# A change to a kernel

A Trainium2 kernel in raw Bass. Each change is traced through the code before it is run; then its result is given, and at the end why.

## The inputs

From the reference program:

~~~python
D_MODEL = 1024
BATCH = 1
SEQ = 256
DEPTH = 2
MLA_HEADS = 8
MLA_NOPE = 64
MLA_ROPE = 32
MLA_QK = MLA_NOPE + MLA_ROPE
MLA_V = 64
MLA_Q_RANK = 384
MLA_KV_RANK = 256
ROPE_BASE = 10000.0
Q_BLOCK = 128
GLA_HEADS = 4
GLA_DK = 64
GLA_DV = 128
GLA_GATE_RANK = 16
GLA_TAU = 16.0
GLA_CHUNK = 64
S5_CH = 512
S5_GROUP = 16
S5_GROUPS = S5_CH // S5_GROUP
S5_STATE = 64
S5_DT_MIN = 0.001
S5_DT_MAX = 0.1
N_BRANCH = 3
BRANCH_W = 512
D_FF = 4 * D_MODEL
EPS = 1e-6
IN_SIZES = (MLA_Q_RANK, MLA_KV_RANK, MLA_ROPE,
            GLA_HEADS * GLA_DK, GLA_HEADS * GLA_DK, GLA_HEADS * GLA_DV, GLA_GATE_RANK, GLA_HEADS * GLA_DV,
            S5_CH,
            N_BRANCH * D_MODEL)
D_IN = sum(IN_SIZES)
DEPTH_2 = 1
HEAD_DIM = 64
HEADS_PER_GROUP = 8
DILATED_GROUPS = ((128, 1), (512, 4), (2048, 16))
N_GROUPS = len(DILATED_GROUPS)
N_ATTN_HEADS = N_GROUPS * HEADS_PER_GROUP
ATTN_W = N_ATTN_HEADS * HEAD_DIM
ATTN_OUT_W = HEADS_PER_GROUP * HEAD_DIM
BLOCK = 128
RMS_EPS = 1e-6
def setup_inputs(seed=0):
    out = dict(first_inputs(seed))
    for name, value in second_inputs(seed + 1).items():
        if name != "x":
            out[name + "_2"] = value
    return out
def setup_inputs(seed=0):
    import zlib
    import numpy as np
    out = dict(_drawn_inputs(seed))
    spreads = {}
    factors = {'mla_q_norm_g': 8.0,
     'mla_kv_norm_g': 8.0,
     'mla_q_head_g': 8.0,
     'mla_k_head_g': 8.0,
     'gla_b_gate': 2.752,
     'gla_out_g': 5.876,
     's5_lam_re': 64.0,
     's5_b_re': 3.423,
     's5_b_im': 3.375,
     's5_c_re': 3.444,
     's5_c_im': 3.448,
     's5_b_glu': 48.772,
     'gate_b': 8.0,
     'rel_bias_table_2': 8.005,
     'b_glu_2': 18.075,
     'b_dw_2': 9.731,
     'b_conv_ln_2': 18.719,
     'b_conv_out_2': 12.407,
     'g_post_ffn_2': 8.524,
     'g_pre_mix_2': 6.216,
     'g_conv_ln_2': 6.663,
     'g_post_mix_2': 7.252}
    for name, (base, spread) in spreads.items():
        noise = np.random.default_rng([zlib.crc32(name.encode()), seed]).standard_normal(out[name].shape)
        drawn = base * np.exp(spread * noise) if base else spread * noise
        out[name] = __import__('jax').numpy.asarray(drawn.astype(out[name].dtype))
    for name, factor in factors.items():
        out[name] = (out[name] * factor).astype(out[name].dtype)
    return out
~~~

## The kernel

This version passes the check below. Parts that the changes do not touch are left out, as marked.

~~~python
import numpy as np
P = 128
T = 256
NT = T // P
DM = 1024
KD = DM // P
DEPTH = 2
HEADS, NOPE, ROPE, VD = 8, 64, 32, 64
QK = NOPE + ROPE
QR, KVR = 384, 256
GH, GDK, GDV, GRANK, CHUNK = 4, 64, 128, 16, 64
S5C, S5G, S5I, S5N = 512, 32, 16, 64
SJ = S5G * S5N // P
FF = 4 * DM
EPS = 1e-6
# ... lines 16 to 31 left out
RING = 3
ROWS = {}
def _rows():
    at = 0
# ... lines 36 to 39 left out
        ROWS[name] = (at, n)
        at += n
    return at
N_ROWS = _rows()
def shape_constants():
    f = np.float32
    parts, where, at = [], {}, 0
    def add(name, a):
        nonlocal at
        full = np.zeros((P, a.shape[1]), f)
        full[:a.shape[0]] = a
        parts.append(full)
        where[name] = (at, a.shape[1])
# ... lines 53 to 58 stand in the diff
    add("keep", np.broadcast_to((np.arange(T) % CHUNK != 0).astype(f), (P, T)).copy())
    pos = np.arange(T, dtype=f)
    inv = (f(10000.0) ** (-np.arange(0, ROPE, 2, dtype=f) / f(ROPE))).astype(f)
    ang = (inv[:, None] * pos[None, :]).astype(f)
    cs = np.zeros((P, T), f)
    sn = np.zeros((P, T), f)
# ... lines 65 to 68 left out
    r = np.zeros((P, ROPE), f)
# ... lines 70 to 72 left out
        r[NOPE + m, h + m] = 1.0
    add("rope_rot", r)
# ... lines 75 to 85 stand in the diff
    def __call__(self, l, k):
        return self.per * l + k + self.base
# ... lines 88 to 113 left out
def build(nc, A, consts_dram, oneh_dram, where, out_dram, scratch):
# ... lines 115 to 121 left out
    A = dict(A, w_in_z=A["w_in"])
# ... lines 123 to 133 left out
    U_Z, U_GV, U_GG, U_UQ, U_UKV, U_QS, U_KS, U_GLU, U_FF = 0, 10, 12, 13, 17, 23, 28, 43, 45
# ... lines 135 to 139 left out
    NU = U_FF + NCH
    PG_BANKS = 3
    PGF = 2
    ctx = ExitStack()
    with ctx:
        def sb(name, shape, dt=f32, c=ctx):
# ... lines 146 to 148 left out
        def sig(name, per, base=0):
            return Signal(sem(name), per, base)
        xt = sb("xt", [P, NT, DM])
# ... lines 152 to 159 left out
        sq = sb("sq", [P, KD, T])
        cst = sb("cst", [P, consts_dram.shape[1]])
# ... lines 162 to 169 left out
        fr = sb("fr", [P, 2, 2, T])
        rows = sb("rows", [P, P])
        cols = sb("cols", [P, P])
        def C(name, p0=0, p1=P):
            at, n = where[name]
# ... lines 175 to 181 left out
        G = sb("G", [P, 3 * KD, T], c=first)
        y_hi = sb("y_hi", [P, 4, T], f32r, c=branch_in)
        y_lo = sb("y_lo", [P, 4, T], f32r, c=branch_in)
# ... lines 185 to 195 left out
        Bn = fr[:, 0, :, :].rearrange("p a (j i) -> p a j i", j=SJ)
        Cn = fr[:, 1, :, :].rearrange("p a (q n) -> p a q n", q=4)
# ... lines 198 to 228 left out
        ps = ctx.enter_context(nc.psum_tensor("ps", [P, 8 * 512], f32))
# ... lines 230 to 239 left out
        def pair(i):
            return bank(i).rearrange("p (a t) -> p a t", a=2)
        PG = [bank(i) for i in range(PG_BANKS)]
# ... lines 243 to 246 left out
        NP = KD // 2
        def piece(x, p):
            return x[:, 2 * p:2 * p + 2, :]
        def tok(x, i):
            return x[:, i // 2, 512 * (i % 2):512 * (i % 2) + 512]
# ... lines 252 to 255 left out
        def ps_piece(p):
            return PAall[:, 2 * T * p:2 * T * p + 2 * T].rearrange("p (a t) -> p a t", t=T)
        def ps_half(k, b):
            at = 2048 * (k - 1) + DM * b
# ... lines 260 to 262 left out
        loaded = [sem(f"loaded{i}") for i in range(RING)]
        def load_sem(l, i):
            return loaded[(NS * l + i) % RING]
        def load_count(l, i):
            return 16 * ((NS * l + i) // RING + 1)
# ... lines 268 to 270 left out
        evac = sig("evac", NU, 1)
        act_step = sig("act_step", STEPS_ACT)
# ... lines 273 to 280 stand in the diff
        norm_ln = sig("norm_ln", 8)
        norm_rs = sig("norm_rs", 4)
        dg_ok = sig("dg_ok", 4)
        ht_ps = sig("ht_ps", 2 * NP)
        tm_out = sig("tm_out", 6)
        mh_ok = sig("mh_ok", NP)
        ml_ok = sig("ml_ok", NP)
        hf_ok = sig("hf_ok", 2 * NP)
        hh_ok = sig("hh_ok", 2 * NP)
        hl_ok = sig("hl_ok", 2 * NP)
# ... lines 291 to 297 stand in the diff
        qk_rs = sig("qk_rs", 2)
        qk_n = sig("qk_n", 2)
# ... lines 300 to 312 left out
        yh_ok = sig("yh_ok", 2)
        yl_ok = sig("yl_ok", 2)
        mg_ok = sig("mg_ok", 3 * NP)
# ... lines 316 to 344 left out
        y_rd = sig("y_rd", 4)
        ge_in = sig("ge_in", 1)
# ... lines 347 to 353 stand in the diff
            return I_FF if c == 0 else I_FF + 4 * c - 2
        def down_at(c):
            return I_FF + 4 * c + (4 if c < NCH - 1 else 2)
        def col(name, i=0, p0=0, p1=P):
            at = ROWS[name][0] + i
            return cols[p0:p1, at:at + 1]
# ... lines 360 to 393 left out
        vec2_in = sig("vec2_in", 0)
# ... lines 395 to 426 left out
        post_ok = sig("post_ok", 0)
# ... lines 428 to 432 left out
        def col2(name, i=0):
            at = ROWS2[name][0] + i
# ... lines 435 to 444 left out
        S_AT, PT_AT = 2048, 3072
        def o2_ps(pr):
            return reverse(PY[:, 0:T].rearrange("p (n c) -> p n c", c=P))
        def norm_rows(act, A_, l, k, b, ready):
            n = 2 * (2 * k + b)
            c = [nt[:, 2 * n + i:2 * n + i + 1] for i in range(4)]
            act.wait_ge(*ready(2 * b))
            A_(tok(sqt, 2 * b), tok(xt, 2 * b), ACT.Square, accum_out=c[0]).then_inc(norm_sq.s, 1)
            act.wait_ge(norm_sq.s, norm_sq(l, n + 1))
            A_(c[1], c[0], ACT.Identity, scale=1.0 / DM, bias=C("eps")).then_inc(norm_ln.s, 1)
            act.wait_ge(*ready(2 * b + 1))
            A_(tok(sqt, 2 * b + 1), tok(xt, 2 * b + 1), ACT.Square, accum_out=c[2]).then_inc(norm_sq.s, 1)
            act.wait_ge(norm_sq.s, norm_sq(l, n + 2))
            act.wait_ge(norm_ln.s, norm_ln(l, n + 1))
            A_(c[3], c[2], ACT.Ln, scale=1.0 / DM, bias=c[1]).then_inc(norm_ln.s, 1)
            act.wait_ge(norm_ln.s, norm_ln(l, n + 2))
            A_(c[3], c[3], ACT.Exp, scale=-0.5).then_inc(norm_rs.s, 1)
            act.wait_ge(norm_rs.s, norm_rs(l, 2 * k + b + 1))
            A_(diag[b], C("ident"), ACT.Copy, scale=c[3]).then_inc(dg_ok.s, 1)
# ... lines 464 to 470 left out
        def norm_lo(dve, stt, l, gain_col, gain, at=0):
            for j in range(KD):
                if j % 2 == 0:
                    dve.wait_ge(hh_ok.s, hh_ok(l, at + j // 2 + 1))
# ... lines 475 to 487 left out
        def merged_hi(act, A_, l, at, p):
            act.wait_ge(hf_ok.s, hf_ok(l, at + p + 1))
            A_(piece(h_hi, p), ps_piece(p), ACT.Copy).then_inc(mh_ok.s, 1)
        def merged(dve, tt, stt, l, first_slab, g, other, at, factor):
            for p in range(NP + 1):
                if p < NP:
                    dve.wait_ge(used.s, used(l, first_slab + p + 1))
                    stt(ps_piece(p), piece(g, p), 1.0, ps_piece(p), ALU.add, ALU.mult).then_inc(mg_ok.s, 1)
                    dve.wait_ge(mg_ok.s, mg_ok(l, at + p + 1))
                    stt(ps_piece(p), ps_piece(p), factor, piece(other, p), ALU.mult, ALU.add).then_inc(hf_ok.s, 1)
                if p:
                    dve.wait_ge(mh_ok.s, mh_ok(l, p))
                    tt(piece(h_lo, p - 1), ps_piece(p - 1), piece(h_hi, p - 1), ALU.subtract).then_inc(ml_ok.s, 1)
        def down(MM, l, w, f, k, first_k, last_k, blocks=(0, 1)):
            by_rows(MM, l, w, f_hi[f], f_lo[f], k, first_k, last_k, ps_tok, blocks)
        def by_rows(MM, l, w, f_h, f_l, k, first_k, last_k, out, blocks=(0, 1)):
# ... lines 504 to 512 left out
                              start=first_k and n == 0, stop=last_k and n == 2, skip_group_check=True)
                    if last_k and n == 2 and 2 * b + h < 3:
                        last.then_inc(tm_out.s, 1)
# ... lines 516 to 534 stand in the diff
                sp.dma_start(tabl[33 * g:33 * g + 32, :], oneh_dram[33 * g:33 * g + 32, 384:408]).then_inc(tab_z.s, 16)
            for g in range(3):
                sp.dma_start(tabl[33 * g + 32:33 * g + 33, :], oneh_dram[33 * g + 32:33 * g + 33, 384:408])\
                    .then_inc(tab_in.s, 16)
            sp.dma_start(wdw, A["w_dw_2"][0]).then_inc(tab_in.s, 16)
        def second_bias(sp):
            for g in range(3):
                sp.dma_start(tabl[33 * g:33 * g + 32, 8 * g:8 * g + 8],
                             A["rel_bias_table_2"][:, 8 * g:8 * g + 8]).then_inc(tab_in.s, 16)
# ... lines 544 to 547 left out
        def sp_second(sp):
            for i in range(N2):
# ... lines 550 to 557 left out
                src = A[w + "_2"][0, r0:r0 + kt * P, c0:c0 + n].rearrange("(k p) n -> p k n", p=P)
                sp.dma_start(slab2(i, raw), src).then_inc(load_sem(L, i), 16)
                if i == J_CO:
                    sp.wait_ge(conv_ok.s, 1)
                    for r, name in enumerate(("g_post_mix_2", "g_post_ffn_2")):
                        spread = bass.AP(A[name].tensor, 0, [[0, P], [1, DM]])
# ... lines 564 to 573 stand in the diff
                if not is_split2(SL2[i]):
                    continue
                pool.wait_ge(hi_done.s, hi_done(L, SPN2[i + 1]))
                pool.wait_ge(used.s, used(L, i - RING + 1))
                nc.gpsimd.tensor_tensor(out=w_lo[(NS * L + i) % RING][:, 0:kt * n], in0=raw[(NS * L + i) % RING][:, 0:kt * n],
                                        in1=w_hi[(NS * L + i) % RING][:, 0:kt * n], op=ALU.subtract).then_inc(lo_done.s, 1)
        def act_second(act):
# ... lines 581 to 583 left out
            def link(ins):
                step[0] += 1
                ins.then_inc(step2_a.s, 1)
                act.wait_ge(step2_a.s, step[0])
            def prep(upto):
                while ready[0] < min(upto, N2):
                    i = ready[0]
                    ready[0] += 1
                    if not is_split2(SL2[i]):
                        continue
                    _, _, kt, _, n = SL2[i]
                    act.wait_ge(load_sem(L, i), load_count(L, i))
                    act.wait_ge(used.s, used(L, i - RING + 1))
                    A_(w_hi[(NS * L + i) % RING][:, 0:kt * n], raw[(NS * L + i) % RING][:, 0:kt * n], ACT.Copy).then_inc(hi_done.s, 1)
            def evacuate(u, last, writes):
                prep(last + RING)
                act.wait_ge(used.s, used(L, last + 1))
                for n, (o, i, f, kw) in enumerate(writes):
                    ins = A_(o, i, f, **kw)
                    if n == len(writes) - 1:
                        ins.then_inc(evac.s, 1)
            def rms(src, n, dst, eps="eps"):
                act.preload_act_table_set("natural_log_exp_and_others")
                link(A_(dst, src, ACT.Ln, scale=1.0 / n, bias=C(eps)))
                return A_(dst, dst, ACT.Exp, scale=-0.5)
            def pre_norm(k):
                for b in range(NT):
# ... lines 611 to 619 stand in the diff
                    if j % 2:
                        ins.then_inc(hh_ok.s, 1)
            def post_norm(k, slab):
                act.preload_act_table_set("natural_log_exp_and_others")
                for b in range(NT):
# ... lines 625 to 645 left out
            for r, (V0, J0, dst) in enumerate(((V_Q, J_Q, q2), (V_K, J_K, k2))):
                for u in range(6):
                    src = PG[(V0 + u) % 3].rearrange("p (n c) -> p n c", c=P)
# ... lines 649 to 657 left out
            A_(rs[:, T:2 * T], PY[:, 0:T], ACT.Copy, scale=1.0 / DM).then_inc(mu_ok.s, 1)
            act.wait_ge(xc_ok.s, 1)
            A_(sq[:, :, :], CA[:, :, :], ACT.Square).then_inc(lsq_ok.s, 1)
# ... lines 661 to 666 left out
            def take_pair(pr):
                act.wait_ge(pv2_ps.s, pr + 1)
                A_(o2_hi[:, pr, :].rearrange("p (n c) -> p n c", c=P), o2_ps(pr), ACT.Copy).then_inc(o2_ok.s, 1)
# ... lines 670 to 672 left out
            for n in range(16):
# ... lines 674 to 677 left out
                A_(PT2[n % 2][:, 0:w], ps[:, PT_AT:PT_AT + w], ACT.Copy).then_inc(pt2_ok.s, 1)
# ... lines 679 to 726 left out
            def link(ins):
                step[0] += 1
                ins.then_inc(step2_d.s, 1)
                dve.wait_ge(step2_d.s, step[0])
            def tt(out, a, b, op):
                return V.tensor_tensor(out=out, in0=a, in1=b, op=op)
            def stt(out, a, s, b, op0, op1):
                return V.scalar_tensor_tensor(out=out, in0=a, scalar=s, in1=b, op0=op0, op1=op1)
# ... lines 735 to 841 left out
        def pe_second(pe):
            MM = nc.tensor.matmul
            ones = C("ones")
# ... lines 845 to 900 left out
            def scores(n):
# ... lines 902 to 906 left out
                for g in range(3):
                    t = (8 * g + h) // 2
                    at = S_AT + w * g
# ... lines 910 to 915 left out
            pe.wait_ge(evac.s, evac(L, V_V + 6))
            scores(0)
            pe.wait_ge(lsq_ok.s, 1)
            sums(sq, KD, PY[:, 0:T]).then_inc(ln_ps.s, 1)
# ... lines 920 to 953 left out
            pe.wait_ge(evac.s, evac(L, V_FF))
# ... lines 955 to 973 left out
        def y_take(dve, l, g, stt):
            dve.wait_ge(y_ps.s, y_ps(l, 2 * g + 2))
            stt(sq[:, g, :], Z[:, Z_SU + g, :], col("s5_d", g), PY[:, 0:T], ALU.mult, ALU.add)\
                .then_inc(y_rd.s, 1)
# ... lines 978 to 1002 stand in the diff
                def load(i):
                    w, r0, kt, c0, n = SLABS[i]
                    src = A[w][one, r0:r0 + kt * P, c0:c0 + n].rearrange("o (k p) n -> (o p) k n", p=P)
                    if i == 2:
                        sp.wait_ge(x_end.s, x_end(l, 0))
                    j = i - RING
                    if j < 0:
                        sp.wait_ge(lo_done.s, lo_done(l - 1, SPN[NS + j + 1]) if l else 1)
                    elif is_split(SLABS[j]):
                        sp.wait_ge(lo_done.s, lo_done(l, SPN[j + 1]))
# ... lines 1013 to 1030 stand in the diff
                            vectors(l + 1)
                        else:
                            second_vectors(sp)
                    if i == I_FF + 12 and l == DEPTH - 1:
# ... lines 1035 to 1046 left out
        def _(pool):
            for l in range(DEPTH):
                for i in range(NS):
# ... lines 1050 to 1053 left out
                    pool.wait_ge(used.s, used(l, i - RING + 1 if l else max(i - RING + 1, 0)))
# ... lines 1055 to 1059 left out
        def _(act):
            step = [0]
            def link(ins, l):
                step[0] += 1
                ins.then_inc(act_step.s, 1)
                act.wait_ge(act_step.s, act_step(l, step[0]))
            A_ = nc.scalar.activation
            act.preload_act_table_set("natural_log_exp_and_others")
            act.wait_ge(consts_in.s, 16)
            for l in range(DEPTH):
                step[0] = 0
                ready = [0]
                def prep(upto):
                    while ready[0] < min(upto, NS):
                        i = ready[0]
                        ready[0] += 1
                        if not is_split(SLABS[i]):
                            continue
                        _, _, kt, _, n = SLABS[i]
                        act.wait_ge(load_sem(l, i), load_count(l, i))
                        act.wait_ge(used.s, used(l, i - RING + 1 if l else max(i - RING + 1, 0)))
                        A_(w_hi[(NS * l + i) % RING][:, 0:kt * n], raw[(NS * l + i) % RING][:, 0:kt * n], ACT.Copy)\
                            .then_inc(hi_done.s, 1)
                def evacuate(u, last, writes):
                    prep(last + RING)
                    act.wait_ge(used.s, used(l, last + 1))
                    for n, (o, i, f, kw) in enumerate(writes):
                        ins = A_(o, i, f, **kw)
# ... lines 1088 to 1096 stand in the diff
                        if j % 2:
# ... lines 1098 to 1105 stand in the diff
                act.wait_ge(cols_ok.s, cols_ok(l, 1))
                h_rounded(0, "norm1_g", 2)
                for u in range(10):
                    n = 2 if u < 9 else 1
                    if u == Z_KPE // 2:
                        wr = [(Z[:, Z_KPE - 1, :], PG[u % PGF][:, 0:T], ACT.Copy, {}),
                              (Z[0:QK, Z_KPE, :], PG[u % PGF][0:QK, T:2 * T], ACT.Copy, {})]
                    else:
                        wr = [(Z[:, 2 * u:2 * u + n, :], PG[u % PGF][:, 0:n * T], ACT.Copy, {})]
                    evacuate(U_Z + u, min(2 * u + 1, 18), wr)
                    if u == 4:
# ... lines 1117 to 1122 stand in the diff
                        A_(SP(P_X2), SS(S_LRE), ACT.Square)
                        at = ROWS["s5_lam_im"][0]
                        A_(SS(S_X3), cols[:, at:at + SJ], ACT.Square)
# ... lines 1126 to 1131 left out
                    if u == 5:
                        act.wait_ge(mat_in.s, mat_in(l, mat_in.per))
                        for r, m in enumerate(("pair", "npair")):
                            for g in range(2):
                                at = where[m][0] + g
                                ins = A_(CC[:, r, :, g, :], Cn[:, r, :, :], ACT.Copy, scale=cst[:, at:at + 1])
                        ins.then_inc(cc_ok.s, 1)
                    if u == 8:
                        act.wait_ge(evac.s, evac(l, 5))
# ... lines 1141 to 1150 left out
                for r, dst in enumerate((BT, CT)):
                    act.wait_ge(bc_ps.s, bc_ps(l, r + 1))
                    src = ps[:, 2048:3072]
                    A_(dst[:, :, :, :].rearrange("p r q n -> p (r q n)"), src, ACT.Copy).then_inc(bc_T.s, 1)
# ... lines 1155 to 1167 left out
                ins.then_inc(evac.s, 1)
                act.wait_ge(evac.s, evac(l, U_GG + 1))
                link(A_(e1[:, :, :], e1[:, :, :], ACT.Exp, scale=-1.0), l)
                A_(e1[:, :, :], e1[:, :, :], ACT.Ln, bias=C("one")).then_inc(gg_ex.s, 1)
# ... lines 1172 to 1183 left out
                def head_rms(k, dst, U):
                    for b in range(4):
                        act.wait_ge(qk_ss.s, qk_ss(l, 4 * k + b + 1))
                        A_(dst[0:QK, 2 * b:2 * b + 2, :].rearrange("p h t -> p (h t)"), PG[(U + b) % PGF][0:QK, :],
                           ACT.Ln, scale=1.0 / QK, bias=C("eps", 0, QK)).then_inc(evac.s, 1)
# ... lines 1189 to 1191 left out
                for s in range(2):
                    for i in range(2):
# ... lines 1194 to 1198 left out
                        A_(ksq[0:NOPE, h:h + 2, :], b, ACT.Square).then_inc(evac.s, 1)
# ... lines 1200 to 1204 left out
                A_(keT.rearrange("p b a c -> p (b a c)"), PO, ACT.Copy).then_inc(keT_ok.s, 1)
                head_rms(1, ksq, U_KS)
                gate(1)
                A_(rr, Z[:, Z_GR:Z_GR + 4, :], ACT.Tanh, scale=0.5).then_inc(gates_t.s, 1)
# ... lines 1209 to 1211 left out
                A_(sq[:, 4:8, :].rearrange("p a t -> p (a t)"), ps[:, 3072:4096], ACT.Square).then_inc(gs_sq.s, 1)
                gate(3)
                for b in range(2):
                    act.wait_ge(gs_ss.s, gs_ss(l, b + 1))
                    A_(o[:, 2 * b:2 * b + 2, :].rearrange("p a t -> p (a t)"), PO,
                       ACT.Ln, scale=1.0 / GDV, bias=C("eps")).then_inc(gs_rd.s, 1)
# ... lines 1218 to 1220 left out
                act.wait_ge(evac.s, evac(l, gate_use(3) + 1))
# ... lines 1222 to 1232 left out
                def take_pair(pr):
                    act.wait_ge(pv_ps.s, pv_ps(l, pr + 1))
                    A_(o_hi[:, pr, :], PO[:, 0:T], ACT.Copy).then_inc(o_pair.s, 1)
                exps(0)
                for n in range(8):
# ... lines 1238 to 1245 left out
                    A_(PTs[n % 2][:, 0:w], PA[3][:, 0:w], ACT.Copy).then_inc(pt_ok.s, 1)
                    if n == 0:
                        act.wait_ge(evac.s, evac(l, gate_use(5) + 1))
                        A_(G[:, KD:KD + 4, :], G[:, KD:KD + 4, :], ACT.Tanh, scale=0.5).then_inc(gates_t.s, 1)
# ... lines 1250 to 1253 left out
                        exps(n + 1)
                take_pair(3)
# ... lines 1256 to 1268 stand in the diff
                    prep(I_OUT + p + 1)
                prep(I_FF)
                for b in range(NT):
                    norm_rows(act, A_, l, 1, b, lambda i: (x_mid.s, x_mid(l, i + 1)))
                    prep(I_FF + 1)
# ... lines 1274 to 1283 left out
        def _(dve):
# ... lines 1285 to 1287 left out
            def link(ins):
                step[0] += 1
                ins.then_inc(dve_step.s, 1)
                dve.wait_ge(dve_step.s, dve_step(lay[0], step[0]))
            def tt(out, a, b, op):
                return V.tensor_tensor(out=out, in0=a, in1=b, op=op)
            def stt(out, a, s, b, op0, op1):
# ... lines 1295 to 1301 stand in the diff
            for l in range(DEPTH):
                step[0] = 0
# ... lines 1304 to 1308 left out
                V.tensor_copy(dtr[:, 2:2 + P].rearrange("j (g n) -> j g n", g=2),
                              dtr[:, 0:2].unsqueeze(2).to_broadcast([SJ, 2, 64])).then_inc(dt_b.s, 1)
                dve.wait_ge(vec_T.s, vec_T(l, 1))
                V.tensor_copy(cols[:, 0:N_ROWS], PY[:, 0:N_ROWS]).then_inc(cols_ok.s, 1)
                V.tensor_copy(SP(P_DT), PY[:, P:P + SJ])
                a = ROWS["gate_b"][0]
                V.tensor_scalar(cols[:, N_ROWS:N_ROWS + 24], PY[:, a:a + 24], 0.5, None, ALU.mult)
                V.tensor_scalar(nb[:, 0:2], PY[:, ROWS["gla_b_gate"][0]:ROWS["gla_b_gate"][0] + 2],
                                -1.0, None, ALU.mult)
                link(V.tensor_scalar(nb[:, 2:6], PY[:, ROWS["s5_b_glu"][0]:ROWS["s5_b_glu"][0] + 4],
# ... lines 1319 to 1324 stand in the diff
                link(V.tensor_scalar(SS(S_LRE), cols[:, a:a + SJ], -1e-4, None, ALU.min))
                mul(SP(P_LR), SS(S_LRE), SP(P_DT))
                mul(SP(P_TH), lim, SP(P_DT))
                link(V.tensor_scalar(SP(P_X0), SP(P_TH), float(1 / (2 * np.pi)), None, ALU.mult))
# ... lines 1329 to 1355 left out
                dve.wait_ge(mat_in.s, mat_in(l, mat_in.per))
# ... lines 1357 to 1370 left out
                for k in range(8):
                    if k == 7:
# ... lines 1373 to 1377 left out
                        ins.then_inc(of_ok.s, 1)
# ... lines 1379 to 1485 left out
                for n in (1, 2):
                    src = d1 if n == 1 else d0[:, 1, :, :]
# ... lines 1488 to 1515 left out
                stt(rr, sq[:, 4:8, :], 0.5, rr, ALU.mult, ALU.mult).then_inc(of_ok.s, 1)
# ... lines 1517 to 1541 left out
                y_, g_ = sq[:, 0:4, :], sq[:, 4:8, :]
                for n in range(8):
# ... lines 1544 to 1547 left out
                    if n == 6:
                        link(V.tensor_scalar(g_, g_, 0.044715, 1.0, ALU.mult, ALU.add))
                        tt(g_, g_, y_, ALU.mult).then_inc(ge_in.s, 1)
# ... lines 1551 to 1562 left out
                    if n == 7:
                        dve.wait_ge(ge_th.s, ge_th(l, 1))
                        stt(y_, g_, 1.0, y_, ALU.add, ALU.mult).then_inc(of_ok.s, 1)
                pair_lo(3)
                gA, gB, gC = (G[:, KD * k:KD * k + KD, :] for k in range(3))
                dve.wait_ge(gates_t.s, gates_t(l, 2))
                for p in range(NP):
# ... lines 1570 to 1587 stand in the diff
                        dve.wait_ge(tm_out.s, tm_out(l, i + 1))
                    else:
                        dve.wait_ge(used.s, used(l, I_OUT + KD))
                    stt(tok(xt, i), ps_out(i), 0.5, tok(xt, i), ALU.mult, ALU.add).then_inc(x_mid.s, 1)
                norm_lo(dve, stt, l, col, "norm2_g", NP)
                for c in range(NCH):
                    f = fr[:, c % 2, :, :]
                    dve.wait_ge(evac.s, evac(l, U_FF + c + 1))
# ... lines 1596 to 1603 left out
                    if l == DEPTH - 1 and c == C_TAB + 1:
                        dve.wait_ge(cols2_ps.s, 1)
                        V.tensor_copy(cols[:, 0:N_ROWS2], PY[:, 256:256 + N_ROWS2]).then_inc(cols2_ok.s, 1)
# ... lines 1607 to 1612 left out
                for i in range(4):
# ... lines 1614 to 1617 left out
                    tt(tok(xt, i), ps_tok(i), tok(xt, i), ALU.add).then_inc(x_end.s, 1)
# ... lines 1619 to 1621 left out
        def _(pe):
# ... lines 1623 to 1633 left out
            def product32(l, i, out, c0, n, x, x0=0, fresh=None):
                w = slab_w(l, i, raw)
                kt = SLABS[i][2]
                for k in range(kt):
                    if fresh is not None and k % 2 == 0:
                        pe.wait_ge(hf_ok.s, hf_ok(l, NP * fresh + k // 2 + 1))
                    last = MM(out, w[:, k, c0:c0 + n], x[:, x0 + k, :], start=k == 0, stop=k == kt - 1)
                return last
            def free(l, u):
                pe.wait_ge(evac.s, evac(l, max(u - PGF + 1, 0)))
            def product(l, i, out, c0, n, x_hi, x_lo, x0=0, fresh=None):
                wh, wl = slab_w(l, i, w_hi), slab_w(l, i, w_lo)
                kt = SLABS[i][2]
                for k in range(kt):
                    if fresh is not None and k % 2 == 0:
                        pe.wait_ge(hl_ok.s, hl_ok(l, NP * fresh + k // 2 + 1))
# ... lines 1650 to 1662 left out
            pe.wait_ge(consts_in.s, 16)
            for l in range(DEPTH):
                ones = C("ones")
# ... lines 1666 to 1669 left out
                def gates(lo, hi):
                    for i in range(lo, hi):
# ... lines 1672 to 1675 left out
                        product32(l, I_GATE + i, pair(u % PGF)[:, i % 2, :], 0, P, hN).then_inc(used.s, 1)
                x_to_h(pe, l, 0, 0)
                pe.wait_ge(vec_in.s, vec_in(l, vec_in.per))
                pe.wait_ge(dt_b.s, dt_b(l, 1))
                nc.tensor.transpose(PY[:, 0:N_ROWS], rows[0:N_ROWS, :], C("ident", 0, N_ROWS)[:, 0:N_ROWS])
# ... lines 1681 to 1686 stand in the diff
                    if t % 2 == 0:
                        free(l, U_Z + t // 2)
                    out = pair((U_Z + t // 2) % PGF)[0:n, t % 2, :]
                    product(l, i, out, 0, n, h_hi, h_lo, fresh=None if t else 0).then_inc(used.s, 1)
                    if t == 11:
                        pe.wait_ge(hf_ok.s, hf_ok(l, NP))
                        pe.wait_ge(lat_sq.s, lat_sq(l, 1))
                        sums(sq, 3, PA[0][:, 0:T])
                        sums(sq[:, 3:5, :], 2, PA[0][:, T:2 * T]).then_inc(lat_ss.s, 1)
# ... lines 1696 to 1708 left out
                def branch(first_slab, x_hi, x_lo, taken):
                    for s in range(4):
                        pe.wait_ge(mg_ok.s, mg_ok(l, taken + s + 1))
# ... lines 1712 to 1723 left out
                pe.wait_ge(of_ok.s, of_ok(l, 1))
# ... lines 1725 to 1935 left out
                pe.wait_ge(of_ok.s, of_ok(l, 3))
# ... lines 1937 to 1947 left out
                pe.wait_ge(evac.s, evac(l, U_FF))
# ... lines 1949 to 1960 left out
                for c in range(NCH):
                    if l == DEPTH - 1 and c == C_TAB:
                        pe.wait_ge(tab_in.s, 16 * 8)
# ... lines 1964 to 1970 stand in the diff
                        nc.tensor.transpose(PY[:, 256:256 + N_ROWS2], rows[0:N_ROWS2, :],
                                            C("ident", 0, N_ROWS2)[:, 0:N_ROWS2]).then_inc(cols2_ps.s, 1)
# ... lines 1973 to 1975 left out
                    for blocks in (((0, 1),) if c < NCH - 1 else ((0,), (1,))):
                        for k in range(2):
# ... lines 1978 to 1984 stand in the diff
ROWS2 = {}
def _rows2():
    at = 0
    for name, n in (("g_pre_mix", 8), ("b_glu", 16), ("b_dw", 8), ("g_conv_ln", 8), ("b_conv_ln", 8),
                    ("b_conv_out", 8), ("g_post_mix", 8), ("g_pre_ffn", 8), ("g_post_ffn", 8)):
        ROWS2[name] = (at, n)
        at += n
    return at
N_ROWS2 = _rows2()
# ... lines 1994 to 2032 left out
def kernel(**inputs):
# ... lines 2034 to 2036 left out
    from concourse.bass_utils import run_bass_kernel_spmd as _run
    nc = _bacc.Bacc("TRN2", target_bir_lowering=False, num_devices=1)
    f32 = _mybir.dt.float32
# ... lines 2040 to 2046 stand in the diff
    out = nc.dram_tensor("out_dram", (1, T, DM), f32, kind="ExternalOutput").ap()
    arrays["distance_table_dram"] = distance_table()
    oneh = nc.dram_tensor("distance_table_dram", (99, 408), f32, kind="ExternalInput").ap()
    scratch = nc.dram_tensor("bias_rows_dram", (24, 384), f32, kind="Internal").ap()
    build(nc, A, consts, oneh, where, out, scratch)
    r = _run(nc, [arrays], core_ids=[0])
    return r.results[0]["out_dram"]
~~~

## The check

Each version is built for the chip and then run in the instruction-level simulator with its race detector on. The run must end, and the outputs must be finite and agree with the reference within bounds. A version can fail by a data race, a semaphore race, a deadlock, NaN or inf, wrong values, a read of memory that it has not written, or a refusal by the build. The simulator fills memory that was never written with NaN and refuses most reads of bytes that still belong to an earlier tile.

## Change 1, to the kernel above

~~~diff
--- before.py
+++ after.py
@@ -53,6 +53,9 @@
         at += a.shape[1]
     i = np.arange(P)
     add("ident", np.eye(P, dtype=f))
+    add("one", np.ones((P, 1), f))
+    add("eps", np.full((P, 1), EPS, f))
+    add("halfpi", np.full((P, 1), np.pi / 2, f))
     add("ones", np.ones((P, P), f))
     add("causal", np.where(i[None, :] <= i[:, None], f(BIG), f(-BIG)).astype(f))
     add("chunk_causal", ((i[:, None] // CHUNK == i[None, :] // CHUNK) & (i[:, None] <= i[None, :])).astype(f))
@@ -75,11 +78,20 @@
     g = (i // S5I) % 2
     add("pair", np.stack([g == 0, g == 1], 1).astype(f))
     add("npair", -np.stack([g == 0, g == 1], 1).astype(f))
-    add("one", np.ones((P, 1), f))
-    add("eps", np.full((P, 1), EPS, f))
-    add("halfpi", np.full((P, 1), np.pi / 2, f))
     second_constants(add)
     return np.concatenate(parts, 1), where
+def packed_vectors(inputs):
+    v = np.zeros((DEPTH, N_ROWS, P), np.float32)
+    for name, (at, n) in ROWS.items():
+        a = np.asarray(inputs[name]).reshape(DEPTH, n, -1)
+        v[:, at:at + n, :a.shape[2]] = a
+    return v
+def packed_matrices(inputs):
+    b = [np.asarray(inputs[k]).reshape(DEPTH, SJ, 2, S5N, S5I).transpose(0, 2, 3, 1, 4).reshape(DEPTH, P, 2 * P)
+         for k in ("s5_b_re", "s5_b_im")]
+    c = [np.asarray(inputs[k]).reshape(DEPTH, 4, 8, S5I, S5N).transpose(0, 2, 3, 1, 4).reshape(DEPTH, P, 2 * P)
+         for k in ("s5_c_re", "s5_c_im")]
+    return np.ascontiguousarray(np.concatenate(b + c, 2))
 class Signal:
     def __init__(self, s, per, base=0):
         self.s, self.per, self.base = s, per, base
@@ -273,8 +285,8 @@
         dve_step = sig("dve_step", STEPS_DVE)
         consts_in = sig("consts_in", 0)
         x_in = [sig(f"x_in{b}", 0) for b in range(NT)]
-        vec_in = sig("vec_in", 16 * (len(ROWS) + 2))
-        mat_in = sig("mat_in", 16 * 6)
+        vec_in = sig("vec_in", 16 * 3)
+        mat_in = sig("mat_in", 16)
         vec_T = sig("vec_T", 1)
         cols_ok = sig("cols_ok", 1)
         norm_sq = sig("norm_sq", 8)
@@ -291,7 +303,7 @@
         lat_sq = sig("lat_sq", 1)
         lat_ss = sig("lat_ss", 1)
         lat_rs = sig("lat_rs", 1)
-        of_ok = sig("of_ok", 4)
+        of_ok = sig("of_ok", 5)
         k_sq = sig("k_sq", 1)
         kv_ps = sig("kv_ps", 4)
         qk_ss = sig("qk_ss", 8)
@@ -347,7 +359,6 @@
         ge_th = sig("ge_th", 1)
         x_mid = sig("x_mid", NP)
         ff_sq = sig("ff_sq", NCH)
-        rows_zero = sig("rows_zero", 0)
         x_end = sig("x_end", NP, NP)
         stored = sig("stored", 0)
         def up_at(c):
@@ -516,19 +527,17 @@
             if NT - 1 in blocks:
                 last.then_inc(used.s, 1)
         def projection(pe, MM, l, weights):
-            for k in range(KD - RING):
+            for k in range(KD - 2):
                 w = weights(k)
                 if k % 2 == 0:
                     pe.wait_ge(ml_ok.s, ml_ok(l, k // 2 + 1))
                 by_rows(MM, l, w, h_hi, h_lo, k, k == 0, False, ps_out)
             pe.wait_ge(ml_ok.s, ml_ok(l, NP))
             for b in range(NT):
-                for k in range(KD - RING, KD):
+                for k in range(KD - 2, KD):
                     by_rows(MM, l, weights(k), h_hi, h_lo, k, False, k == KD - 1, ps_out, (b,))
         def second_vectors(sp):
-            for name, (at, n) in ROWS2.items():
-                src = A[name + "_2"][0:1].rearrange("o (j p) -> (o j) p", p=P)
-                sp.dma_start(rows[at:at + n, :], src).then_inc(vec2_in.s, 16)
+            sp.dma_start(rows[0:N_ROWS2, :], A["vectors_2"]).then_inc(vec2_in.s, 16)
         def second_tables(sp):
             sp.dma_start(oneh, oneh_dram[:, 0:384]).then_inc(tab_in.s, 16)
             for g in range(3):
@@ -564,10 +573,11 @@
                         sp.dma_start(gp[:, r, :], spread).then_inc(gp_in.s, 16)
                 if i == 2:
                     sp.wait_ge(x_end.s, x_end(L, 0))
-            for b in range(NT):
-                sp.wait_ge(post_ok.s, 4 + 2 * b + 2)
-                sp.dma_start(out_dram[0, P * b:P * b + P, :], xt[:, b, :]).then_inc(stored.s, 16)
-            sp.wait_ge(stored.s, 16 * NT)
+            for i in range(4):
+                sp.wait_ge(post_ok.s, 4 + i + 1)
+                sp.dma_start(out_dram[0, P * (i // 2):P * (i // 2) + P, 512 * (i % 2):512 * (i % 2) + 512], tok(xt, i))\
+                    .then_inc(stored.s, 16)
+            sp.wait_ge(stored.s, 16 * 4)
         def pool_second(pool):
             for i in range(N2):
                 _, _, kt, _, n = SL2[i]
@@ -611,9 +621,8 @@
                     norm_rows(act, A_, L, k - 1, b,
                               lambda i: (x_end.s, x_end(L, i + 1 - NP)) if k == 1 else (post_ok.s, i + 1))
             def h_rounded(k, gain, upto):
+                prep(upto)
                 for j in range(KD):
-                    if j == 4:
-                        prep(upto)
                     if j % 2 == 0:
                         act.wait_ge(ht_ps.s, ht_ps(L, NP * k + j // 2 + 1))
                     ins = A_(h_hi[:, j, :], ps_h(j), ACT.Copy, scale=col2(gain, j))
@@ -978,25 +987,15 @@
         block = ctx.enter_context(nc.Block())
         @block.sync
         def _(sp):
-            sp.wait_ge(rows_zero.s, 1)
-            sp.dma_start(cst[:, :], consts_dram).then_inc(consts_in.s, 16)
-            for b in range(NT):
-                sp.dma_start(xt[:, b, :], A["x"][0, P * b:P * b + P, :]).then_inc(x_in[b].s, 16)
+            sp.dma_start(xt[:, 0, :], A["x"][0, 0:P, :]).then_inc(x_in[0].s, 16)
+            n = where["ones"][0]
+            sp.dma_start(cst[:, 0:n], consts_dram[:, 0:n]).then_inc(consts_in.s, 16)
+            sp.dma_start(xt[:, 1, :], A["x"][0, P:2 * P, :]).then_inc(x_in[1].s, 16)
             for l in range(DEPTH):
                 one = slice(l, l + 1)
                 def vectors(v):
                     one = slice(v, v + 1)
-                    for name, (at, n) in ROWS.items():
-                        src = A[name][one]
-                        if name.startswith("s5_lam"):
-                            src = src.rearrange("o (j g) n -> (o j) (g n)", g=2)
-                        elif name == "s5_d":
-                            src = src.rearrange("o (q g) i -> (o q) (g i)", q=4)
-                        elif "head_g" in name:
-                            pass
-                        else:
-                            src = src.rearrange("o (j p) -> (o j) p", p=P)
-                        sp.dma_start(rows[at:at + n, 0:src.shape[1]], src).then_inc(vec_in.s, 16)
+                    sp.dma_start(rows[0:N_ROWS, :], A["vectors"][v]).then_inc(vec_in.s, 16)
                     sp.dma_start(dtr[:, 0:2], A["s5_log_dt"][one].rearrange("o (j g) -> (o j) g", g=2))\
                       .then_inc(vec_in.s, 16)
                     sp.dma_start(wg, A["gla_w_gate"][one].rearrange("o r n -> (o r) n")).then_inc(vec_in.s, 16)
@@ -1013,18 +1012,14 @@
                     else:
                         sp.wait_ge(used.s, used(l, j + 1))
                     if i == 4:
-                        for r, name in enumerate(("s5_b_re", "s5_b_im")):
-                            for g in range(2):
-                                mat = A[name][one].rearrange("o (j g) n i -> (o g) n j i", g=2)[g]
-                                sp.dma_start(Bn[64 * g:64 * g + 64, r, :, :], mat).then_inc(mat_in.s, 16)
-                        for r, name in enumerate(("s5_c_re", "s5_c_im")):
-                            mat = A[name][one].rearrange("o (q g) i n -> (o g i) q n", q=4)
-                            sp.dma_start(Cn[:, r, :, :], mat).then_inc(mat_in.s, 16)
+                        sp.dma_start(fr[:, :, :, :].rearrange("p a b t -> p (a b t)"), A["matrices"][l])\
+                            .then_inc(mat_in.s, 16)
                     sp.dma_start(slab_w(l, i, raw), src).then_inc(load_sem(l, i), 16)
                 for i in range(NS):
                     load(i)
-                    if i == 1 and l == 0:
+                    if i == 0 and l == 0:
                         vectors(0)
+                        sp.dma_start(cst[:, n:], consts_dram[:, n:]).then_inc(consts_in.s, 16)
                     if i == I_FF + 6:
                         sp.wait_ge(x_mid.s, x_mid(l, 4))
                         if l + 1 < DEPTH:
@@ -1088,9 +1083,8 @@
                         if n == len(writes) - 1:
                             ins.then_inc(evac.s, 1)
                 def h_rounded(k, gain, upto):
+                    prep(upto)
                     for j in range(KD):
-                        if j == 4:
-                            prep(upto)
                         if j % 2 == 0:
                             act.wait_ge(ht_ps.s, ht_ps(l, NP * k + j // 2 + 1))
                         ins = A_(h_hi[:, j, :], ps_h(j), ACT.Copy, scale=col(gain, j))
@@ -1098,8 +1092,10 @@
                             ins.then_inc(hh_ok.s, 1)
                 def x_ready(i):
                     return (x_end.s, x_end(l, i + 1 - NP)) if l else (x_in[i // 2].s, 16)
+                if l:
+                    prep(1)
+                norm_rows(act, A_, l, 0, 0, x_ready)
                 prep(1)
-                norm_rows(act, A_, l, 0, 0, x_ready)
                 act.wait_ge(vec_in.s, vec_in(l, vec_in.per))
                 A_(dtr[:, 0:2], dtr[:, 0:2], ACT.Exp).then_inc(dt_row.s, 1)
                 norm_rows(act, A_, l, 0, 1, x_ready)
@@ -1117,6 +1113,7 @@
                         act.wait_ge(evac.s, evac(l, 5))
                         A_(sq[:, 0:5, :], Z[:, Z_CQ:Z_CQ + 5, :], ACT.Square).then_inc(lat_sq.s, 1)
                     if u == 1:
+                        act.wait_ge(consts_in.s, 32)
                         act.wait_ge(lam_a.s, lam_a(l, 1))
                         A_(SS(S_R), SP(P_LR), ACT.Exp)
                         A_(SP(P_R), SP(P_LR), ACT.Exp)
@@ -1256,13 +1253,13 @@
                 for u in range(2):
                     b = pair((U_GLU + u) % PGF)
                     evacuate(U_GLU + u, I_GLU + u, [
-                        (sq[:, 4 + 2 * u + i, :], b[:, i, :], ACT.Tanh,
+                        (b[:, i, :], b[:, i, :], ACT.Tanh,
                          dict(scale=0.25, bias=nb[:, 2 + 2 * u + i:3 + 2 * u + i])) for i in range(2)])
                 act.preload_act_table_set("natural_log_exp_and_others")
                 prep(I_BRC)
-                act.wait_ge(of_ok.s, of_ok(l, 4))
                 for p in range(2):
-                    A_(y_hi[:, 2 * p:2 * p + 2, :], sq[:, 2 * p:2 * p + 2, :], ACT.Copy).then_inc(yh_ok.s, 1)
+                    act.wait_ge(of_ok.s, of_ok(l, 4 + p))
+                    A_(y_hi[:, 2 * p:2 * p + 2, :], pair((U_GLU + p) % PGF), ACT.Copy).then_inc(yh_ok.s, 1)
                 prep(I_BRC + 4)
                 for p in range(NP):
                     merged_hi(act, A_, l, NP, p)
@@ -1295,7 +1292,6 @@
                 return V.scalar_tensor_tensor(out=out, in0=a, scalar=s, in1=b, op0=op0, op1=op1)
             def split_lo(dst, src, src_hi):
                 return tt(dst, src, src_hi, ALU.subtract)
-            V.memset(rows[:, :], 0.0).then_inc(rows_zero.s, 1)
             for i, s_ in enumerate((lo_done, used, evac) + (x_end,) * x_end.base):
                 V.memset(st[:, i:i + 1], 0.0).then_inc(s_.s, 1)
             dve.wait_ge(consts_in.s, 16)
@@ -1319,6 +1315,7 @@
                                      0.5, None, ALU.mult))
                 dve.wait_ge(cols_ok.s, cols_ok(l, 1))
                 norm_lo(dve, stt, l, col, "norm1_g")
+                dve.wait_ge(consts_in.s, 32)
                 norm_h(dve, V, l, col, "norm1_g")
                 a = ROWS["s5_lam_re"][0]
                 lim = cols[:, ROWS["s5_lam_im"][0]:ROWS["s5_lam_im"][0] + SJ]
@@ -1570,18 +1567,19 @@
                     dve.wait_ge(used.s, used(l, I_BRB + p + 1))
                     stt(piece(gB, p), piece(gB, p), 1.0, ps_piece(p), ALU.add, ALU.mult).then_inc(mg_ok.s, 1)
                 dve.wait_ge(of_ok.s, of_ok(l, 3))
-                dve.wait_ge(evac.s, evac(l, U_GLU + 2))
-                stt(y_, g_, 1.0, y_, ALU.add, ALU.mult).then_inc(of_ok.s, 1)
+                for p in range(2):
+                    b = pair((U_GLU + p) % PGF)
+                    dve.wait_ge(evac.s, evac(l, U_GLU + p + 1))
+                    stt(b, b, 1.0, sq[:, 2 * p:2 * p + 2, :], ALU.add, ALU.mult).then_inc(of_ok.s, 1)
                 for p in range(2):
                     dve.wait_ge(yh_ok.s, yh_ok(l, p + 1))
-                    tt(y_lo[:, 2 * p:2 * p + 2, :], sq[:, 2 * p:2 * p + 2, :], y_hi[:, 2 * p:2 * p + 2, :],
+                    tt(y_lo[:, 2 * p:2 * p + 2, :], pair((U_GLU + p) % PGF), y_hi[:, 2 * p:2 * p + 2, :],
                        ALU.subtract).then_inc(yl_ok.s, 1)
                 for p in range(NP):
                     dve.wait_ge(used.s, used(l, I_BRA + p + 1))
-                    stt(piece(gA, p), piece(gA, p), 1.0, ps_piece(p), ALU.add, ALU.mult).then_inc(mg_ok.s, 1)
-                    dve.wait_ge(mg_ok.s, mg_ok(l, NP + p + 1))
-                    ins = tt(piece(gB, p), piece(gB, p), piece(gA, p), ALU.add)
-                link(ins)
+                    link(stt(ps_piece(p), piece(gA, p), 1.0, ps_piece(p), ALU.add, ALU.mult))
+                    tt(piece(gB, p), ps_piece(p), piece(gB, p), ALU.add).then_inc(mg_ok.s, 1)
+                dve.wait_ge(mg_ok.s, mg_ok(l, 2 * NP))
                 merged(dve, tt, stt, l, I_BRC, gC, gB, 2 * NP, 0.25)
                 for i in range(4):
                     if i < 3:
@@ -1681,6 +1679,7 @@
                 nc.tensor.transpose(PY[:, P:P + SJ], dtr[:, 2:2 + P], C("ident", 0, SJ)[:, 0:SJ])\
                     .then_inc(vec_T.s, 1)
                 x_to_h(pe, l, 0, 1)
+                pe.wait_ge(consts_in.s, 32)
                 for t, (c0, n) in enumerate(Z_COLS):
                     i = I_Z + t
                     weights(l, i)
@@ -1964,7 +1963,7 @@
                         MM(PY[0:24, 0:384], tabl, oneh, start=True, stop=True).then_inc(brow_ps.s, 1)
                     if l == DEPTH - 1 and c == C_TAB + 1:
                         pe.wait_ge(brow_ok.s, 1)
-                        pe.wait_ge(vec2_in.s, 16 * len(ROWS2))
+                        pe.wait_ge(vec2_in.s, 16)
                         for j in range(KD):
                             nc.tensor.transpose(PY[:, CONVW * j:CONVW * j + CONVW], wdw[:, P * j:P * j + P],
                                                 C("ident", 0, CONVW)[:, 0:CONVW])
@@ -1978,7 +1977,7 @@
                             down(MM, l, weights(l, down_at(c) + k), c % 2, k, c == 0 and k == 0,
                                  c == NCH - 1 and k == 1, blocks)
             pe_second(pe)
-STEPS_ACT, STEPS_DVE = 5, 208
+STEPS_ACT, STEPS_DVE = 5, 211
 TWO_PI = (6.28125, 0.0019350051879882812, 3.019915981956753e-07)
 HD2, ATTN_W, CONVW, FFN2 = 64, 1536, 31, 2816
 EPS_LN = 1e-5
@@ -2040,7 +2039,16 @@
     table, where = shape_constants()
     arrays, A = {"shape_constants_dram": table}, {}
     consts = nc.dram_tensor("shape_constants_dram", table.shape, f32, kind="ExternalInput").ap()
+    packed = set(ROWS) | {name + "_2" for name in ROWS2} - {"g_post_mix_2", "g_post_ffn_2"}
+    packed |= {"s5_b_re", "s5_b_im", "s5_c_re", "s5_c_im"}
+    laid_out = {"vectors": packed_vectors(inputs), "matrices": packed_matrices(inputs),
+                "vectors_2": _np.concatenate([_np.asarray(inputs[name + "_2"]).reshape(-1, P) for name in ROWS2])}
+    for name, a in laid_out.items():
+        arrays[f"{name}_dram"] = a
+        A[name] = nc.dram_tensor(f"{name}_dram", a.shape, f32, kind="ExternalInput").ap()
     for name in _INS + _INS2:
+        if name in packed:
+            continue
         a = _np.ascontiguousarray(inputs[name])
         arrays[f"in_{name}_dram"] = a
         A[name] = nc.dram_tensor(f"in_{name}_dram", a.shape, _mybir.dt.from_np(a.dtype), kind="ExternalInput").ap()
~~~

### Trace

**Step 1. The hunks in order.**
- Constants: "one", "eps", "halfpi" move to just after "ident", so "ones" starts at column 128 + 3 = 131.
- New `packed_vectors`, `packed_matrices`: host arrays [2, N_ROWS, 128] and [2, 128, 1024].
- `vec_in` becomes 16*3, `mat_in` 16, `of_ok` 5 per layer; `rows_zero` goes.
- `projection`: split point moves from k = 5 to k = 6.
- `second_vectors`: one DMA into `rows[0:N_ROWS2]`.
- Output store: four half-row DMAs instead of two.
- Both `h_rounded`: `prep(upto)` moves in front of the loop.
- Start of the sync stream: x block 0, `cst[:, 0:n]` (+16 on `consts_in`), x block 1; later `cst[:, n:]` (+16 on `consts_in`).
- Matrices: one DMA into `fr`.
- ACT: first `prep(1)` after `norm_rows` when l = 0; a wait for `consts_in` 32 at u == 1; GLU tanh stays in PSUM; `y_hi` read from PSUM.
- DVE: the memset of `rows` goes, wait 32 before `norm_h`; GLU product in PSUM; the A merge written to `ps_piece`.
- PE: wait 32 before the Z products; `vec2_in` 16.
- `STEPS_DVE` 208 to 211; packed names skipped in `kernel`.

**Step 2. Packed layouts.** Does `packed_matrices` match the old views? B goes (D, j16, g2, n64, i16) to (D, g, n, j, i), hence partition 64g + n and column 16j + i. `Bn` is `fr[:, 0]` viewed as `p a j i` with j = 16: equal, with re then im as a. C goes (D, q4, g8, i16, n64) to (D, g, i, q, n), hence partition 16g + i and column 64q + n, matching `Cn`. Four pieces of 256 fill the 1024 columns of `fr`. The DMA keeps its place at i == 4, after the same waits, and sends 16 once, equal to the new `per`.

**Step 3. Rows and the removed memset.** Who now writes the pad that the head gains leave? `v = np.zeros((DEPTH, N_ROWS, P)...)` supplies zeros, and the DMA covers every byte of `rows[0:N_ROWS, :]`, which is exactly what the PE transposes. `ROWS2` sums to 8 + 16 + 7*8 = 80 rows, and `vectors_2` stacks the same names in the same order. Three DMAs increment `vec_in` (rows, dtr, wg), which gives 48. The only wait on `rows_zero` that is printed was in the removed sync line. The two post gains still needed for `spread` are left out of `packed`.

**Step 4. Projection and `prep`.** With KD - 2 = 6, k = 0, 2, 4 wait for `ml_ok` 1, 2, 3, then NP covers k = 6, 7. Block 0 runs k = 6, 7 and then block 1 does; `used` increments only with block 1, once per slab. Two slabs are held in a ring of three.

Can the earlier `prep(upto)` deadlock? It waits for `used` counts. The first slab fed by the new h needs all eight `h_hi` columns, so no such count could have arrived between j = 0 and j = 4 either. The move takes away no progress that `prep` was relying on.

**Step 5. GLU in PSUM.** U_GLU = 43, so u = 0 uses PG[1] and u = 1 uses PG[0]. ACT writes tanh over bank 1 and signals `evac` 44; DVE waits for `evac(l, U_GLU + p + 1)`, multiplies in place and signals `of_ok` 4. ACT then copies to `y_hi` and signals `yh_ok`; DVE then subtracts. For p = 0 the users of bank 1 are chained; while ACT reads bank 1 for p = 0, DVE writes bank 0 for p = 1. The `stt` has one PSUM tensor input and one SBUF input, which is legal. `sq[:, 0:4]` is ready by `of_ok(l, 3)`.

Who reuses these banks? Unit 45 belongs to FF, which lies downstream of the branch that consumes `y_lo`, then of `ml_ok`, `x_mid` and norm2. The definition of `PAall` is left out. The printed chain orders FF, and the wait for `ml_ok` in `projection` orders `ps_out`.

**Step 6. The A merge.** For p = 0 to 3: wait for `used`, `link(stt(ps_piece(p), ...))`, then `tt` reading `ps_piece(p)` increments `mg_ok` to NP + p + 1. PE may overwrite the piece only after that, so the second read is covered. Four links replace one: 208 + 3 = 211. The final wait for 2*NP protects `gB` before `merged`.

**Step 7. Stores.** `post_ok` thresholds are 5, 6, 7, 8 for i = 0 to 3, by halves, and the final `stored` wait takes the whole 64. Any partial mix is harmless there because only the total is awaited. The increments stand in left-out lines.

**Step 8. First reads of the constants.** The first part holds ident, one, eps, halfpi. `norm_rows` uses "eps" and "ident"; the early transposes use "ident" only. "pair" at u == 5 and the sums over "ones" come after waits for 32. `n` in the sync function is 131, and `load` has its own local `n`, so `cst[:, n:]` is the intended slice. The bytes are split correctly, provided that each threshold names the right DMA.

**Step 9. Which increments can meet `consts_in` 16?** The sync stream issues:
1. x block 0
2. `sp.dma_start(cst[:, 0:n], ...).then_inc(consts_in.s, 16)`
3. x block 1
4. `load(0)`
5. the three DMAs of `vectors(0)`
6. `sp.dma_start(cst[:, n:], consts_dram[:, n:]).then_inc(consts_in.s, 16)`

Is there a wait between items 2 and 6 that needs the first constants? `load(0)` has j = -3 and l = 0, so it waits for `lo_done` >= 1, and DVE's memset of `st` supplies that without any constants. `vectors(0)` has no wait. SP never waits for `consts_in`, so both constant DMAs can be in flight together.

Each covers 128 partitions, and its 16 counts arrive separately, one from each DMA engine. The Trainium skill's "DMA: Bandwidth & Descriptors" says that DMAs issued from one engine do not complete in FIFO order, and that with two in flight on one semaphore a wait for the first multiple can pass on counts from the later one; it asks for one semaphore per in-flight slot. Example: 15 engines finish item 2, an engine among them also finishes item 6, and the count is 16 while one engine's share of `cst[:, 0:131]` is missing.

Three streams wait for exactly 16: `act.wait_ge(consts_in.s, 16)`, `dve.wait_ge(consts_in.s, 16)` and `pe.wait_ge(consts_in.s, 16)`. ACT then reads "eps" and "ident". The waits for 32 are sound, since only both totals reach them, but they come later. The old code had one DMA on this semaphore, so 16 was unambiguous; `x_in` still has a semaphore per block.

**Step 10. Forecast.** Packing, counts, PSUM reuse and merges close on printed lines. The open fault is the shared `consts_in`: its waits for 16 can be satisfied by either DMA, from the very first instructions. In the simulator the first constants may well land early and the values be right, so a detected semaphore race is likelier than NaN or wrong numbers. The remaining doubt is whether the detector treats same-queue DMAs as ordered. The forecast is a semaphore race on `consts_in`.

Verdict before the run: it fails with a semaphore race (chance of passing: 30 in 100).

### Result

The version failed with a semaphore race.

~~~text
SemaphoreRace: Activation (I-2054) waits for semaphore $109 consts_in >= 16, which can be met by SP (I-53) (incremented it to 16) and also by SP (I-60) (incremented it to 32): on hardware the wait may pass after either.
~~~

## Trying a fix

Step 9 found this fault: the Activation wait `consts_in >= 16` (I-2054) can be met by either SP increment, I-53 or I-60, on `$109`. The second constants DMA needs its own semaphore, and the DVE and PE streams share the slip.

~~~diff
--- before.py
+++ after.py
@@ -285,4 +285,5 @@
         dve_step = sig("dve_step", STEPS_DVE)
         consts_in = sig("consts_in", 0)
+        consts_rest = sig("consts_rest", 0)
         x_in = [sig(f"x_in{b}", 0) for b in range(NT)]
         vec_in = sig("vec_in", 16 * 3)
@@ -1020,5 +1021,5 @@
                     if i == 0 and l == 0:
                         vectors(0)
-                        sp.dma_start(cst[:, n:], consts_dram[:, n:]).then_inc(consts_in.s, 16)
+                        sp.dma_start(cst[:, n:], consts_dram[:, n:]).then_inc(consts_rest.s, 16)
                     if i == I_FF + 6:
                         sp.wait_ge(x_mid.s, x_mid(l, 4))
@@ -1114,5 +1115,5 @@
                         A_(sq[:, 0:5, :], Z[:, Z_CQ:Z_CQ + 5, :], ACT.Square).then_inc(lat_sq.s, 1)
                     if u == 1:
-                        act.wait_ge(consts_in.s, 32)
+                        act.wait_ge(consts_rest.s, 16)
                         act.wait_ge(lam_a.s, lam_a(l, 1))
                         A_(SS(S_R), SP(P_LR), ACT.Exp)
@@ -1316,5 +1317,5 @@
                 dve.wait_ge(cols_ok.s, cols_ok(l, 1))
                 norm_lo(dve, stt, l, col, "norm1_g")
-                dve.wait_ge(consts_in.s, 32)
+                dve.wait_ge(consts_rest.s, 16)
                 norm_h(dve, V, l, col, "norm1_g")
                 a = ROWS["s5_lam_re"][0]
@@ -1680,5 +1681,5 @@
                     .then_inc(vec_T.s, 1)
                 x_to_h(pe, l, 0, 1)
-                pe.wait_ge(consts_in.s, 32)
+                pe.wait_ge(consts_rest.s, 16)
                 for t, (c0, n) in enumerate(Z_COLS):
                     i = I_Z + t
~~~

Each constants semaphore now has one DMA and one total of 16, so no wait can be met by the other transfer. The removed `rows_zero` offsets the added semaphore. All three printed waits for 32 move together, leaving none that would deadlock. The remaining risk is a fault hidden behind this early stop, such as bank reuse in the GLU or a constant read in a left-out line before its wait. A pass is likelier than not. Chance of passing: 80 in 100.

The patched version passed the check.

The run confirms that a separate semaphore removes the race; the patched version was not run on a chip. The patch cures the fault: each of the two constants semaphores counts a single DMA. It adds no wait between the transfers, so they may still be in flight together, and it takes back no other part of the change. The five edits were tested as a whole, so the run proves none of them alone.

## Why change 1 failed

The deciding rule is in the message, and the DMA page of the Trainium skill agrees: completion is not FIFO per issuing engine, and two DMAs in flight on one semaphore can fill each other's count. The passing kernel has the same waits for 16, protected by a single constants DMA.

A chip could be harmed: ACT's `norm_rows` could read "eps" or "ident" before they fully landed. The page reports stale reads of this kind on trn2; for this kernel, not run.

The trace in hindsight. The forecast was right. Step 9 decided it, by asking which increments could meet the wait and whether anything on SP stood between them. Of the other steps, the counts in steps 3 and 6 hold when recounted: 80 rows, 48 on `vec_in`, 208 + 3 = 211.

The failing run settles step 10's doubt: the detector does not treat the two SP DMAs as ordered. Whether the values would have stayed right is not run. Step 5 left `PAall` open, and step 7's `post_ok` increments stand in left-out lines, so step 10 went too far in saying that counts and PSUM reuse close on printed lines; the patched version passed with both parts in place.

To carry over. When several DMAs count on the same semaphore, check every wait below their total: if the DMAs can be in flight together, a partial count does not say which one landed. Give each its own semaphore, wait for the total, or order the later DMA after the wait or after the increments that the wait counts.
